# A change to a kernel

A Trainium2 kernel in Tile. Each change is traced through the code before it is run; then its result is given, and at the end why.

## The inputs

From the reference program:

~~~python
D_MODEL = 1024
BATCH = 1
SEQ = 256
DEPTH = 2
HEAD_DIM = 64
ATT_HEADS = D_MODEL // 128
ATT_WIDTH = ATT_HEADS * HEAD_DIM
DILATED_CONFIGS = ((128, 1), (512, 4), (2048, 16))
BLOCK = 128
ROPE_THETA = 10000.0
RWKV_HEAD = 64
RWKV_HEADS = D_MODEL // 128
RWKV_WIDTH = RWKV_HEADS * RWKV_HEAD
DECAY_LORA = 64
AAA_LORA = 64
GATE_LORA = 128
RWKV_COLS = 3 * RWKV_WIDTH + DECAY_LORA + AAA_LORA + GATE_LORA
GMLP_CHUNK = 128
GMLP_GROUPS = 8
GMLP_WIDTH = D_MODEL // 2
GMLP_GROUP_DIM = GMLP_WIDTH // GMLP_GROUPS
N_BRANCH = 3
IN_COLS = 3 * ATT_WIDTH + RWKV_COLS + 2 * GMLP_WIDTH + N_BRANCH * D_MODEL
D_FF = 2816
CONV_WIDTH = 3
RMS_EPS = 1e-6
LN_EPS = 1e-5
GN_EPS = 64e-5
N_HEADS = 8
KV_HEADS = 2
GROUP = N_HEADS // KV_HEADS
Q_DIM = N_HEADS * HEAD_DIM
KV_DIM = KV_HEADS * HEAD_DIM
WINDOW = 128
NUM_BUCKETS = 32
MAX_DISTANCE = 128
CONV_DIM = 512
CONV_WIDTH_2 = 31
N_BRANCHES = 2
GATE_DIM = N_BRANCHES * D_MODEL
PLE_DIM = 256
NEG_INF = -1e9
def setup_inputs(seed=0):
    out = dict(first_inputs(seed))
    for name, value in second_inputs(seed + 1).items():
        if name != "x":
            out[name + "_2"] = value
    return out
def setup_inputs(seed=0):
    import zlib
    import numpy as np
    out = dict(_drawn_inputs(seed))
    spreads = {}
    factors = {'norm_mix': 3.244,
     'rwkv_w_up': 8.0,
     'rwkv_a0': 8.0,
     'rwkv_k_k': 6.893,
     'rwkv_k_a': 5.451,
     'rwkv_gn_w': 8.0,
     'rwkv_gn_b': 8.0,
     'gmlp_ln_g': 8.0,
     'gmlp_ln_b': 8.0,
     'gmlp_b_s': 6.561,
     'ffn_conv_b': 8.0,
     'rel_bias_2': 8.0,
     'norm_ffn1_2': 5.476,
     'norm_mix_2': 6.201,
     'q_norm_2': 8.0,
     'k_norm_2': 8.0,
     'sink_2': 8.0,
     'conv_b_2': 12.279,
     'conv_ln_g_2': 20.535,
     'conv_ln_b_2': 20.197,
     'norm_ffn2_2': 6.141,
     'norm_pe_2': 64.0}
    for name, (base, spread) in spreads.items():
        noise = np.random.default_rng([zlib.crc32(name.encode()), seed]).standard_normal(out[name].shape)
        drawn = base * np.exp(spread * noise) if base else spread * noise
        out[name] = __import__('jax').numpy.asarray(drawn.astype(out[name].dtype))
    for name, factor in factors.items():
        out[name] = (out[name] * factor).astype(out[name].dtype)
    return out
~~~

## The kernel

This version passes the check below. Parts that the changes do not touch are left out, as marked.

~~~python
from contextlib import ExitStack
import math
import numpy as np
import concourse.bass as bass
import concourse.tile as tile
from concourse import mybir
F32 = mybir.dt.float32
F32R = mybir.dt.float32r
AF = mybir.ActivationFunctionType
ALU = mybir.AluOpType
AX = mybir.AxisListType
PSUM = bass.MemoryType.PSUM
DRAM = bass.MemoryType.DRAM
MUL, ADD, SUB, MAX = ALU.mult, ALU.add, ALU.subtract, ALU.max
S = 256
D = 1024
NF = 22
DEPTH = 2
NT = 511
C1 = -0.5 * math.exp(-0.5)
ADA_EVERY = 0.65
PTAPS = 8
PBANKS = (4, 2, 2)
PACE = 0.25
VA = {}
VB = {}
def _cols(table, spec):
    at = 0
    for name, n in spec:
        table[name] = at
        at += n
    return at
NVA = _cols(VA, [("norm_mix", 8), ("norm_ffn", 8), ("mu", 14), ("w0", 4), ("a0", 4), ("k_k", 4), ("k_a", 4),
                 ("r_k", 4), ("gn_w", 4), ("gn_b", 4), ("cw0", 22), ("cw1", 22), ("cw2", 22), ("cb", 22), ("ada", 48), ("ln_g", 4), ("ln_b", 4)])
NVB = _cols(VB, [("norm_ffn1", 8), ("norm_mix", 8), ("norm_ffn2", 8), ("norm_pe", 8), ("qn", 4), ("kn", 1),
                 ("cw", 124), ("cb", 4), ("lg", 4), ("lb", 4)])
CA = {}
NCA = _cols(CA, [("ident", 128), ("blk", 128), ("blk2", 2), ("smask", 128), ("lev", 384), ("eye", 64), ("scan", 256),
                 ("cos", 256), ("sin", 256), ("lnc", 384), ("causal", 128)])
class K:
    def __init__(self, tc, ctx, ins):
        self.tc, self.nc, self.ins = tc, tc.nc, ins
        E = ctx.enter_context
        self.const = E(tc.tile_pool(name="const", bufs=1))
        self.xp = E(tc.tile_pool(name="xp", bufs=9))
        self.hp = E(tc.tile_pool(name="hp", bufs=17))
        self.wk = E(tc.tile_pool(name="wk", bufs=5))
        self.pm = E(tc.tile_pool(name="pm", bufs=PBANKS[0], space=PSUM))
        self.pa = E(tc.tile_pool(name="pa", bufs=PBANKS[1], space=PSUM))
        self.pr = E(tc.tile_pool(name="pr", bufs=PBANKS[2], space=PSUM))
        self.dr = E(tc.tile_pool(name="dr", bufs=1, space=DRAM))
        self.n = 0
        self.bg = []
        self.due = 0.0
        self.wps = []
        self.turn = {"raw": 0, "split": 0}
        nc = self.nc
        self.ones = self.const.tile([128, 128], F32, name="ones")
        nc.vector.memset(self.ones, 1.0 / D)
        self.cols = {}
        self.ca = self.const.tile([128, NCA], F32, name="ca")
    def load_ident(self):
        self.nc.sync.dma_start(self.ca[:, :128], self.ins["ca"][:, :128])
    def load_consts(self):
        m = CA["cos"]
        self.nc.sync.dma_start(self.ca[:, 128:m], self.ins["ca"][:, 128:m])
        self.nc.sync.dma_start(self.ca[:, m:], self.ins["ca"][:, m:])
    def c(self, name, n):
        return self.ca[:, CA[name]:CA[name] + n]
    def k(self, value):
        if value not in self.cols:
            t = self.const.tile([128, 1], F32, name=f"k{len(self.cols)}")
            self.nc.vector.memset(t, value)
            self.cols[value] = t
        return self.cols[value]
    def nm(self, p="t"):
        self.n += 1
        return f"{p}{self.n}"
    def x1(self):
        return self.xp.tile([128, S], F32, tag="x", name=self.nm("x"))
    def tmp(self, n=512):
        if n <= S:
            return self.wk.tile([128, S], F32, tag="t1", name=self.nm("t"), bufs=8)[:, :n]
        return self.wk.tile([128, 512], F32, tag="t2", name=self.nm("t"), bufs=4)[:, :n]
    def h1(self):
        return self.hp.tile([128, S], F32, tag="h", name=self.nm("h"))
    def ps(self):
        return self.pm.tile([128, 512], F32, tag="mm", name=self.nm("ps"))
    def rec(self):
        return self.pr.tile([128, 512], F32, tag="rec", name=self.nm("rec"))
    def aux(self):
        return self.pa.tile([128, 512], F32, tag="aux", name=self.nm("aux"))
    def ring(self, kind):
        pools = [(p, n) for p, nr, ns in self.wps for n in [nr if kind == "raw" else ns] if n]
        order = [(p, n) for r in range(max(n for _, n in pools)) for p, n in pools if r < n]
        i = self.turn[kind]
        self.turn[kind] += 1
        return order[i % len(order)]
    def wload(self, src, n):
        nc = self.nc
        step = 1024 if n % 1024 == 0 else 768
        parts = []
        for a in range(0, n, step):
            m = min(n - a, step)
            p, b = self.ring("raw")
            raw = p.tile([128, 1024], F32, tag="raw", bufs=b, name=self.nm("raw"))
            nc.sync.dma_start(raw[:, :m], src[:, a:a + m])
            p, b = self.ring("split")
            hi = p.tile([128, 1024], F32R, tag="hi", bufs=b, name=self.nm("hi"))
            lo = p.tile([128, 1024], F32R, tag="lo", bufs=b, name=self.nm("lo"))
            nc.scalar.copy(hi[:, :m], raw[:, :m])
            nc.vector.tensor_tensor(lo[:, :m], raw[:, :m], hi[:, :m], SUB)
            parts.append((hi, lo))
        self.tick()
        def get(c, w=128):
            i, o = c // step, c % step
            return parts[i][0][:, o:o + w], parts[i][1][:, o:o + w]
        return get
    def tick(self, step=ADA_EVERY):
        self.due += step
        while self.due >= 1:
            self.due -= 1
            if self.bg:
                self.bg.pop(0)()
    def weights(self, pool, raw, split):
        self.wps.append((pool, raw, split))
    def mm3(self, ps, w, x, first, last):
        mm = self.nc.tensor.matmul
        mm(ps, w[0], x[0], start=first, stop=False)
        mm(ps, w[0], x[1], start=False, stop=False)
        mm(ps, w[1], x[0], start=False, stop=last)
    def fpair(self, w, x, kt, cols, ps=None):
        ps = self.ps() if ps is None else ps
        for i, c in enumerate(cols):
            for k in range(kt):
                self.mm3(ps[:, i * S:(i + 1) * S], w(c + k * 128), x[k], k == 0, k == kt - 1)
        return ps
    def fmulti(self, ws, x, kt, cols):
        ps = [[self.ps()[:, :S], self.aux()[:, :S]] for _ in ws]
        for k in range(kt):
            for w, p in zip(ws, ps):
                for i, c in enumerate(cols):
                    self.mm3(p[i], w(c + k * 128), x[k], k == 0, k == kt - 1)
        return ps
    def tpair(self, w, x, tt):
        ps = self.ps()
        mm = self.nc.tensor.matmul
        sl = slice(tt * 128, tt * 128 + 128)
        for k in range(8):
            h, l = w(k * 256, 256)
            mm(ps[:, :256], x[k][0][:, sl], h, start=k == 0, stop=False)
            mm(ps[:, :256], x[k][1][:, sl], h, start=False, stop=False)
            mm(ps[:, :256], x[k][0][:, sl], l, start=False, stop=k == 7)
        return ps
    def split(self, src, scale=None, pool=None, tag="h", **kw):
        nc = self.nc
        pool = pool or self.hp
        h = pool.tile([128, S], F32R, tag=tag, name=self.nm("h"), **kw)
        l = pool.tile([128, S], F32R, tag=tag, name=self.nm("l"), **kw)
        if scale is None:
            nc.scalar.copy(h, src)
            nc.vector.tensor_tensor(l, src, h, SUB)
        else:
            nc.scalar.activation(h, src, AF.Copy, scale=scale)
            nc.vector.scalar_tensor_tensor(l, src, scale, h, MUL, SUB)
        return h, l
    def mean_sq(self, x, scale=None, tail=False):
        nc = self.nc
        acc, last = None, None
        for k in range(8):
# ... lines 171 to 173 left out
            else:
                nc.scalar.activation(sq, x[k], AF.Square, scale=scale[:, k:k + 1])
            if k == 7 and tail:
                last = sq
                break
            if acc is not None:
                nc.vector.tensor_tensor(sq, acc, sq, ADD)
            acc = sq
        ps = self.aux()
        parts = [acc] if last is None else [acc, last]
        for t in range(2):
# ... lines 185 to 187 left out
    def rms(self, x, spread=True, tail=False, both=False):
        r = self.inv_rms(self.mean_sq(x, None, tail))
        b = self.spread(r, spread)
        return (r, b) if both else b
    def inv_rms(self, ms):
        nc = self.nc
        r = self.wk.tile([128, 4], F32, tag="st", name=self.nm("rc"), bufs=4)[:, :2]
        nc.scalar.activation(r, ms, AF.Sqrt, bias=self.k(1e-6))
        nc.vector.reciprocal(r, r)
        return r
    def spread(self, r, copy=True):
        nc = self.nc
        ps = self.aux()
        for t in range(2):
            nc.tensor.matmul(ps[:, t * 128:t * 128 + 128], r[:, t:t + 1].to_broadcast([128, 128]), self.c("ident", 128), start=True, stop=True)
        if not copy:
            return ps[:, :S]
        o = self.wk.tile([128, S], F32, tag="rstd", name=self.nm("r"), bufs=2)
        nc.scalar.copy(o, ps[:, :S])
        return o
    def headsum(self, sq, n, ps=None):
        nc = self.nc
        ps = self.aux() if ps is None else ps
        for i in range(n):
            for t in range(2):
                o = (i * 2 + t) * 2
                nc.tensor.matmul(ps[:, o:o + 2], sq[:, i * S + t * 128:i * S + t * 128 + 128], self.c("blk2", 2), start=True, stop=True)
        return ps[:, :n * 4]
    def headback(self, r, i, ps):
        nc = self.nc
        for t in range(2):
            o = (i * 2 + t) * 2
            nc.tensor.matmul(ps[:, t * 128:t * 128 + 128], r[:, o * 64:o * 64 + 128], self.c("ident", 128), start=True, stop=True)
    def headrstd(self, sq, n, scale, eps, ps=None):
        nc = self.nc
        ps = self.headsum(sq, n, ps)
        m = n * 4
        v = self.wk.tile([128, 20], F32, tag="hr", name=self.nm("hv"), bufs=8)[:, :m]
        nc.vector.tensor_scalar(v, ps, scale, eps, MUL, ADD)
        r = self.wk.tile([128, 20], F32, tag="hr", name=self.nm("hr"), bufs=8)[:, :m]
        nc.scalar.sqrt(r, v)
        nc.vector.reciprocal(r, r)
        u = self.wk.tile([128, 20], F32, tag="hr", name=self.nm("hu"), bufs=8)[:, :m]
# ... lines 231 to 234 left out
        nc.vector.tensor_tensor(v3(w, m), r.unsqueeze(2).to_broadcast([128, m, 64]), u.unsqueeze(2).to_broadcast([128, m, 64]), MUL)
        return w
class Order:
    def __init__(self):
        self.now = 0.0
        self.live = []
        self.done = set()
    def add(self, name, gen, delay=0.5):
        self.live.append([self.now + delay, len(self.live), name, gen])
    def _step(self, e):
        try:
            e[0] = max(e[0], self.now - 2.0) + PACE * next(e[3])
        except StopIteration:
            self.live.remove(e)
            self.done.add(e[2])
    def advance(self, dt):
        self.now += dt
        while self.live:
            e = min(self.live, key=lambda q: q[0])
            if e[0] > self.now:
                break
            self._step(e)
    def finish(self, *names):
        while not all(n in self.done for n in names):
            e = min(self.live, key=lambda q: q[0])
            self.now = max(self.now, e[0])
            self._step(e)
def v3(t, a):
    return t.rearrange("p (a b) -> p a b", a=a)
def ada_task(G, l, f, mods, cact):
    def run():
        nc = G.nc
        p, b = G.ring("raw")
        raw = p.tile([128, D], F32, tag="raw", bufs=b, name=G.nm("raw"))
        nc.sync.dma_start(raw, G.ins["w_ada"][l, f // 2, :, (f % 2) * D:(f % 2) * D + D])
        nc.vector.scalar_tensor_tensor(raw, raw, 1.0, cact, MUL, MUL, accum_out=mods[f // 8][:, f % 8:f % 8 + 1])
    return run
class LayerA:
    def __init__(self, G, l, pool, cact, first=None, late=None):
        nc = G.nc
        self.G, self.l = G, l
        self.pool = p = pool
        self.vec = p.tile([128, NVA], F32, tag="vec", name=G.nm("vec"))
        nc.sync.dma_start(self.vec, G.ins["va"][l])
        self.mods = [p.tile([128, 8], F32, tag=f"mod{i}", name=G.nm("mod")) for i in range(6)]
        self.lora = p.tile([128, 512], F32, tag="lora", name=G.nm("lora"), bufs=1)
        self.gup = p.tile([128, 512], F32, tag="gup", name=G.nm("gup"), bufs=1)
        if first is None:
            self.load_small()
        else:
            for n, j in enumerate((0, 4, 1, 5, 2, 6, 3, 7)):
                if n == 6:
                    late()
                raw = first.tile([128, 2, D], F32, tag="ada", bufs=8, name=G.nm("raw"))
                nc.sync.dma_start(raw, v3(G.ins["w_ada"][l, j], 2))
                for h in range(2):
                    f = 2 * j + h
                    nc.vector.scalar_tensor_tensor(raw[:, h, :], raw[:, h, :], 1.0, cact, MUL, MUL, accum_out=self.mods[f // 8][:, f % 8:f % 8 + 1])
        G.bg += [ada_task(G, l, f, self.mods, cact) for f in range(0 if first is None else 16, 48)]
    def load_small(self):
        G = self.G
        G.nc.sync.dma_start(self.lora, G.ins["lora"][self.l])
        G.nc.sync.dma_start(self.gup, G.ins["g_up"][self.l])
    def col(self, name, i=0):
        return self.vec[:, VA[name] + i:VA[name] + i + 1]
    def cols(self, name, n):
        return self.vec[:, VA[name]:VA[name] + n]
def mod_cols(G, L, i, norm):
    nc = G.nc
    sh = L.pool.tile([128, 8], F32, tag=f"sh{i}", name=G.nm("sh"))
    a = L.pool.tile([128, 8], F32, tag=f"am{i}", name=G.nm("am"))
    at = VA["ada"] + 24 * i
    for k in range(0, 8, 2):
        c = slice(k, k + 2)
        nc.vector.tensor_tensor(sh[:, c], L.mods[3 * i][:, c], L.vec[:, at + k:at + k + 2], ADD)
        nc.vector.tensor_tensor(a[:, c], L.mods[3 * i + 1][:, c], L.vec[:, at + 8 + k:at + 10 + k], ADD)
        nc.vector.scalar_tensor_tensor(a[:, c], a[:, c], 1.0, L.vec[:, VA[norm] + k:VA[norm] + k + 2], ADD, MUL)
    return a, sh
def gate_cols(G, L, i, factor):
    nc = G.nc
    g = L.pool.tile([128, 8], F32, tag=f"gt{i}", name=G.nm("gt"))
    nc.vector.tensor_tensor(g, L.mods[3 * i + 2], L.vec[:, VA["ada"] + 24 * i + 16:VA["ada"] + 24 * i + 24], ADD)
    if factor != 1.0:
        nc.vector.tensor_scalar(g, g, factor, None, MUL)
    return g
def modulated(G, x, a, sh):
    nc = G.nc
    r = G.rms(x, False, True)
    out = []
    for k in range(8):
        t = G.tmp(S)
        nc.vector.tensor_tensor(t, x[k], r, MUL)
        nc.scalar.activation(t, t, AF.Identity, scale=a[:, k:k + 1], bias=sh[:, k:k + 1])
        out.append(G.split(t))
    return out
def halves(ps):
    return ps if isinstance(ps, list) else [ps[:, :S], ps[:, S:]]
def shifted(G, L, ps, ids, mp, tag, bufs):
    nc = G.nc
    z = mp.tile([128, 2, S], F32, tag=tag, name=G.nm("z"), bufs=bufs)
    for i, f in enumerate(ids):
        p = halves(ps)[i]
        nc.scalar.activation(z[:, i, :], p, AF.Copy, scale=L.omm[:, f:f + 1])
        nc.vector.scalar_tensor_tensor(z[:, i, 1:], p[:, :S - 1], L.col("mu", f), z[:, i, 1:], MUL, ADD)
    return z
BUFS = dict(P=1, iP=1, kkn=1, kp=1, BK=1, AR=2, bv=2, uv=8, SA=1, SR=2, BT=2, AT=2, Q=4, R=2, X=2, Y=2, W=2, ST=3, y=2)
def rwkv_pair(G, L, mp, p, zk, zr, zv, zwa, tw, sg, out, O):
    while p and f"inv{p - 1}" not in O.done:
        yield 0.5
    nc = G.nc
    mm = nc.tensor.matmul
    act = nc.scalar.activation
    tt = nc.vector.tensor_tensor
# ... lines 348 to 350 left out
    def big(tag, shape):
        return mp.tile([128] + shape, F32, tag=tag, name=G.nm(tag), bufs=BUFS[tag])
    def ch(t):
        return t.rearrange("p (c j) -> p c j", j=64)
    th = G.tmp(S)
    ps = G.rec()
# ... lines 357 to 367 left out
    ps = G.rec()
# ... lines 369 to 377 left out
    rin = G.wk.tile([128, 20], F32, tag="hr", name=G.nm("rin"), bufs=8)[:, :4]
# ... lines 379 to 384 left out
    ps = G.rec()
# ... lines 386 to 395 left out
    BK = big("BK", [2, 4, 64])
# ... lines 397 to 399 left out
    AR = big("AR", [4, 2, 64])
# ... lines 401 to 403 left out
    Pe = G.wk.tile([128, 4], F32, tag="Pe", name=G.nm("Pe"), bufs=2)
# ... lines 405 to 408 left out
    ps = G.rec()
# ... lines 410 to 414 left out
    UV = [big("uv", [128]) for _ in range(4)]
    ps = G.rec()
# ... lines 417 to 422 left out
    def stack(c):
        return BK[:, c // 2, 2 * (c % 2):2 * (c % 2) + 2, :]
    SA, SR = big("SA", [2, 4, 64]), big("SR", [2, 4, 64])
    for h in range(2):
        bs = 64 * h
        ps = G.rec()
# ... lines 429 to 434 left out
    BT = big("BT", [4, 128])
    ps = G.rec()
# ... lines 437 to 440 left out
    WV = big("W", [2, 128])
    ps = G.rec()
# ... lines 443 to 449 left out
    AT = big("AT", [4, 64])
    at = AT.rearrange("p (h t) j -> p h t j", t=2)
    nc.vector.tensor_copy(at[64:128], SA[64:128, :, 0::2, :])
    nc.vector.tensor_copy(at[0:64], SA[0:64, :, 1::2, :])
    def lev(m):
        return G.ca[:, CA["lev"] + 64 * m:CA["lev"] + 64 * m + 64].unsqueeze(1).to_broadcast([128, 4, 64])
    yield 0.6
    Q = big("Q", [4, 64])
    tt(Q, AT, lev(0), MUL)
    tt(Q, Q, G.c("eye", 64).unsqueeze(1).to_broadcast([128, 4, 64]), ADD)
    for m in range(1, 6):
        yield 0.7
        R = big("R", [4, 64])
        nc.vector.transpose(R.rearrange("p a b -> p (a b)"), Q.rearrange("p a b -> p (a b)"))
        X = big("X", [4, 64])
        tt(X, AT, lev(m), MUL)
        yield 0.6
        ps = G.rec()
        for g in range(4):
            for bs in (0, 64):
                mm(ps[bs:bs + 64, g * 64:g * 64 + 64], X[bs:bs + 64, g, :], R[bs:bs + 64, g, :], start=True, stop=True)
        yield 0.7
        Y = big("Y", [S])
        nc.scalar.copy(Y, ps[:, :S])
        yield 0.5
        ps = G.rec()
        for g in range(4):
            for bs in (0, 64):
# ... lines 478 to 481 left out
        Q = nQ
        if m == 3:
            O.done.add(f"inv{p}")
    yield 0.5
    y = big("y", [S])
    ST = None
    for c in range(4):
        bu = 64 if c % 2 == 0 else 0
        U = UV[c]
        Wc = WV[bu:bu + 64, c // 2, :]
        if ST is not None:
            for h in range(2):
                bs = 64 * h
                psw = G.rec()
                mm(psw[bu:bu + 64, 0:64], AR[bs:bs + 64, c, 0, :], ST[bs:bs + 64, :], start=True, stop=True)
                yield 0.4
                tt(Wc[:, bs:bs + 64], psw[bu:bu + 64, 0:64], Wc[:, bs:bs + 64], ADD)
        yield 0.4
        psu = G.rec()
        for h in range(2):
            bs = 64 * h
# ... lines 503 to 506 left out
        if c < 3:
            pss = G.rec()
            for h in range(2):
                bs = 64 * h
# ... lines 511 to 515 left out
            else:
                tt(nST, pss[:, :64], ST, ADD)
                ts(nST, nST, Pe[:, c:c + 1], None, MUL)
        psy = G.rec()
        for h in range(2):
            bs = 64 * h
            o = psy[bs:bs + 64, 0:64]
            mm(o, U[:, bs:bs + 64], SR[:, h, c, :], start=True, stop=ST is None)
            if ST is not None:
                mm(o, ST[bs:bs + 64, :], AR[bs:bs + 64, c, 1, :], start=False, stop=True)
        yield 0.4
        nc.scalar.copy(y[:, c * 64:c * 64 + 64], psy[:, :64])
        if c < 3:
            ST = nST
    ps = G.rec()
    mm(ps[:, :S], G.c("blk", 128), y, start=True, stop=True)
    yield 0.8
# ... lines 533 to 535 left out
    yield 0.8
    r = G.headrstd(sq, 1, 1.0 / 64, 64e-5, G.rec())
    yield 1.2
    ps = G.rec()
    G.headback(r, 0, ps[:, :S])
    yield 0.6
    tt(y, y, ps[:, :S], MUL)
    stt(y, y, L.col("gn_w", p), bv, MUL, ADD)
    ps = G.rec()
    mm(ps[:, :S], L.gup[:, p * 128:p * 128 + 128], sg, start=True, stop=True)
    yield 0.8
    o = mp.tile([128, S], F32, tag="yr", name=G.nm("yr"), bufs=4)
    stt(o, y, L.col("gn_b", p), ps[:, :S], ADD, MUL)
    out[p] = o
def rope(G, mp, ps):
    nc = G.nc
    tt = nc.vector.tensor_tensor
    rot = G.tmp()
    for q, s in ((0, 32), (32, 0), (64, 96), (96, 64)):
        nc.scalar.copy(rot[q:q + 32, :], ps[s:s + 32, :])
    qk = mp.tile([128, 512], F32, tag="qk", name=G.nm("qk"), bufs=2)
    tt(v3(qk, 2), v3(ps, 2), G.c("cos", S).unsqueeze(1).to_broadcast([128, 2, S]), MUL)
    tt(v3(rot, 2), v3(rot, 2), G.c("sin", S).unsqueeze(1).to_broadcast([128, 2, S]), MUL)
    tt(qk, qk, rot, ADD)
    return qk
def attention_a(G, mp, qk, V, pair, out):
    nc = G.nc
    mm = nc.tensor.matmul
    tt = nc.vector.tensor_tensor
    ident = G.c("ident", 128)
    scs, pts = [], []
    parts = ((0, 0, 128), (1, 128, 384))
    for hh in range(2):
        bs = 64 * hh
        sp = G.aux()
        mm(sp[:, 0:128], qk[bs:bs + 64, 0:128], qk[bs:bs + 64, 256:384], start=True, stop=True)
        mm(sp[:, 128:384], qk[bs:bs + 64, 128:256], qk[bs:bs + 64, 256:512], start=True, stop=True)
        yield 0.7
        sc = G.tmp(384)
        nc.vector.scalar_tensor_tensor(sc, sp[:, :384], 0.125, G.c("lnc", 384), MUL, ADD)
        st = G.wk.tile([128, 4], F32, tag="st", name=G.nm("st"), bufs=4)
        for q, a, b in parts:
            nc.vector.tensor_reduce(st[:, q:q + 1], sc[:, a:b], AX.X, MAX, negate=True)
            nc.scalar.activation(sc[:, a:b], sc[:, a:b], AF.Exp, bias=st[:, q:q + 1], accum_out=st[:, 2 + q:3 + q])
        scs.append((sc, st))
    yield 1.8
    for sc, st in scs:
        nc.vector.reciprocal(st[:, 2:4], st[:, 2:4])
        for q, a, b in parts:
            nc.scalar.activation(sc[:, a:b], sc[:, a:b], AF.Copy, scale=st[:, 2 + q:3 + q])
    yield 1.0
    for sc, st in scs:
        tp = G.aux()
        for q in range(3):
            nc.tensor.transpose(tp[:, q * 128:q * 128 + 128], sc[:, q * 128:q * 128 + 128], ident)
        yield 0.5
        pt = G.tmp(384)
        nc.scalar.copy(pt, tp[:, :384])
        pts.append(pt)
    yield 0.6
    po = G.aux()
    for hh in range(2):
        bs = 64 * hh
        h = 2 * pair + hh
        pt = pts[hh]
        v0, v1 = V[0][:, h * 64:h * 64 + 64], V[1][:, h * 64:h * 64 + 64]
        mm(po[bs:bs + 64, 0:128], v0, pt[:, 0:128], start=True, stop=True)
        mm(po[bs:bs + 64, 128:256], v0, pt[:, 128:256], start=True, stop=False)
        mm(po[bs:bs + 64, 128:256], v1, pt[:, 256:384], start=False, stop=True)
    yield 0.6
    out[pair] = G.split(po[:, :S], pool=mp, tag="ys", bufs=9)
def mix_a(G, L, x, l, mp, pre, dbg=None):
    nc = G.nc
    mm = nc.tensor.matmul
    tt = nc.vector.tensor_tensor
# ... lines 611 to 615 left out
    L.omm = L.pool.tile([128, 14], F32, tag="omm", name=G.nm("omm"))
    nc.vector.tensor_scalar(L.omm, L.cols("mu", 14), -1.0, 1.0, MUL, ADD)
    L.half = L.pool.tile([128, 16], F32, tag="halfc", name=G.nm("halfc"))
    L.w0h, L.a0h, L.kah, L.okah = (L.half[:, 4 * i:4 * i + 4] for i in range(4))
# ... lines 620 to 623 left out
    L.lnb = L.pool.tile([128, 4], F32, tag="lnb", name=G.nm("lnb"))
    nc.vector.tensor_scalar(L.lnb, L.cols("ln_b", 4), float(D), None, MUL)
    L.rkblk = []
    for p in range(4):
        t = mp.tile([128, 128], F32, tag=f"rkb{p}", name=G.nm("rkb"))
        nc.vector.tensor_scalar(t, G.c("blk", 128), 64.0, L.col("r_k", p), MUL, MUL)
        L.rkblk.append(t)
    def pair(i):
        return G.fpair(G.wload(w_in[l, i], 2048), h, 8, (0, 1024))
    O = Order()
    cost = 5.2
    first = G.fmulti(pre or [G.wload(w_in[l, i], 2048) for i in (12, 6)], h, 8, (0, 1024))
    zg = shifted(G, L, first[0], (12, 13), mp, "zg", 1)
# ... lines 637 to 641 left out
    nc.vector.tensor_scalar(sg, sg, 0.5, 0.5, MUL, ADD)
    yr, ya, yg = [None] * 4, [None] * 4, [None] * 4
    zkr, zv = {}, {}
    V = [mp.tile([128, 512], F32, tag="V", name=G.nm("V"), bufs=2) for _ in range(2)]
    gv = []
    gu = []
    def z_kr(p):
        zkr[p] = shifted(G, L, pair(6 + p) if p else first[1], (4 + p, p), mp, "zkr", 3)
        O.advance(cost)
    def z_v(j):
        z = shifted(G, L, first[2] if j == 0 and len(first) > 2 else pair(10 + j), (8 + 2 * j, 9 + 2 * j), mp, "zv", 1)
        zv[2 * j], zv[2 * j + 1] = z[:, 0, :], z[:, 1, :]
        O.advance(cost)
    def start(p):
        O.add(f"r{p}", rwkv_pair(G, L, mp, p, zkr[p][:, 0, :], zkr[p][:, 1, :], zv[p], zwa, tw, sg, yr, O), 1.0)
    def values(i):
        w = G.wload(w_in[l, 4 + i], 2048)
        for t in range(2):
            ps = G.tpair(w, h, t)
            nc.scalar.copy(V[t][:, i * 256:i * 256 + 256], ps[:, :256])
            O.advance(cost / 2)
    def heads(i):
        qk = rope(G, mp, pair(i))
        O.add(f"a{i}", attention_a(G, mp, qk, V, i, ya), 2.5)
        O.advance(cost)
    def gmlp_v():
        gv.extend(mp.tile([128, 512], F32, tag="V", name=G.nm("gv"), bufs=2) for _ in range(2))
        for i in range(2):
            w = G.wload(w_in[l, 15 + i], 2048)
            for t in range(2):
                ps = G.tpair(w, h, t)
                act(gv[t][:, i * 256:i * 256 + 256], ps[:, :256], AF.Gelu_apprx_tanh)
                O.advance(cost / 2)
    def gmlp_u(i):
        u = mp.tile([128, 2, S], F32, tag="qk", name=G.nm("gu"), bufs=2)
        act(u, v3(pair(13 + i), 2), AF.Gelu_apprx_tanh)
        gu.append(u)
        O.advance(cost)
    def gmlp_bias():
        tt(ws, ws, G.c("causal", 128).unsqueeze(1).to_broadcast([128, 8, 128]), MUL)
        yield 1.5
        for p in range(4):
            ps = G.aux()
            for g in range(2):
                mm(ps[:, g * 128:g * 128 + 128], G.ones, ws[:, 2 * p + g, :], start=True, stop=True)
            yield 0.7
            for g in range(2):
                o = bsp[64 * g:64 * g + 64, p, :]
                stt(o, ps[64 * g:64 * g + 64, g * 128:g * 128 + 128], L.lnb[64 * g:64 * g + 64, p:p + 1], o, MUL, ADD)
    def gmlp_norm(t):
        st = G.wk.tile([128, 6], F32, tag="bn", name=G.nm("bn"), bufs=2)
        nc.vector.bn_stats(st, gv[t])
        ag = G.wk.tile([128, 4], F32, tag="ag", name=G.nm("ag"), bufs=2)
        nc.vector.bn_aggr(ag[:, 0:2], st)
        yield 1.0
        act(ag[:, 2:3], ag[:, 1:2], AF.Sqrt, bias=G.k(1e-5))
        yield 0.5
        nc.vector.reciprocal(ag[:, 2:3], ag[:, 2:3])
        nc.vector.tensor_scalar(gv[t], gv[t], ag[:, 0:1], ag[:, 2:3], SUB, MUL)
    def gmlp_out():
        for p in range(4):
            ps = G.aux()
            for t in range(2):
                for g in range(2):
                    mm(ps[64 * g:64 * g + 64, t * 128:t * 128 + 128], gv[t][:, (2 * p + g) * 64:(2 * p + g) * 64 + 64],
                       ws[:, 2 * p + g, :], start=True, stop=True)
            yield 0.8
            s = G.tmp(S)
            stt(v3(s, 2), v3(ps[:, :S], 2), L.col("ln_g", p), bsp[:, p, :].unsqueeze(1).to_broadcast([128, 2, 128]), MUL, ADD)
            tt(s, s, gu[p // 2][:, p % 2, :], MUL)
            yg[p] = G.split(s, pool=mp, tag="ys", bufs=9)
    merged = [None] * 4
    def gates(n):
        out = []
        for dp in range(4):
            g = mp.tile([128, 512], F32, tag="gate", name=G.nm("gate"), bufs=4)
            act(g, pair(17 + 4 * n + dp), AF.Tanh, scale=0.5)
            out.append(g)
            O.advance(cost)
        return out
    def branch(n, y, gate):
        for dp in range(4):
            if dp % 2 == 0:
                w = G.wload(G.ins["w_branch"][l, n, dp // 2], 2048)
            ps = G.fpair(w, y, 4, ((dp % 2) * 1024, (dp % 2) * 1024 + 512))
            if merged[dp] is None:
                merged[dp] = mp.tile([128, 512], F32, tag="mg", name=G.nm("mg"), bufs=4)
                stt(merged[dp], gate[dp], 1.0, ps, ADD, MUL)
            else:
                stt(gate[dp], gate[dp], 1.0, ps, ADD, MUL)
                tt(merged[dp], merged[dp], gate[dp], ADD)
            O.advance(cost / 2)
# ... lines 734 to 743 left out
    ws = mp.tile([128, 8, 128], F32, tag="ws", name=G.nm("ws"), bufs=1)
    nc.sync.dma_start(ws, G.ins["w_s"][l])
    bsp = mp.tile([128, 4, 128], F32, tag="bsp", name=G.nm("bsp"), bufs=1)
# ... lines 747 to 753 left out
    heads(3)
    O.add("gb", gmlp_bias())
    gate = gates(0)
    O.finish("a0", "a1", "a2", "a3")
    branch(0, ya, gate)
    gmlp_v()
    O.add("n0", gmlp_norm(0))
    O.add("n1", gmlp_norm(1))
    gmlp_u(0)
    gmlp_u(1)
# ... lines 764 to 788 left out
def down(G, s, w_out, evac):
    out = []
    for d in range(8):
        ps = G.ps()
        for c in range(2):
            w = G.wload(w_out[d, c], 11 * 128)
            for k in range(11):
                G.mm3(ps[:, :S], w(k * 128), s[c * 11 + k], c + k == 0, c == 1 and k == 10)
        o = G.x1()
        evac(d, o, ps[:, :S])
        out.append(o)
    return out
def ffn_a(G, L, x, l, mp):
# ... lines 802 to 807 left out
    for f in range(NF):
        ps = first[f] if f < 2 else G.fpair(G.wload(G.ins["ffn_up"][l, f], 2048), h, 8, (0, 1024))
        a, g = halves(ps)
        t = G.tmp(S)
        nc.scalar.activation(t, a, AF.Identity, scale=L.col("cw2", f), bias=L.col("cb", f))
        stt(t[:, 1:], a[:, :S - 1], L.col("cw1", f), t[:, 1:], MUL, ADD)
        stt(t[:, 2:], a[:, :S - 2], L.col("cw0", f), t[:, 2:], MUL, ADD)
        nc.scalar.activation(t, t, AF.Gelu_apprx_tanh)
        nc.vector.tensor_tensor(t, t, g, MUL)
        s.append(G.split(t, pool=mp, tag="s", bufs=46))
    gt = gate_cols(G, L, 1, 1.0)
    return down(G, s, G.ins["ffn_down"][l], lambda d, o, ps: stt(o, ps, gt[:, d:d + 1], x[d], MUL, ADD))
class LayerB:
    def __init__(self, G, l, pool):
        nc = G.nc
        self.vec = pool.tile([128, NVB], F32, tag="vecb", name=G.nm("vec"))
        nc.sync.dma_start(self.vec, G.ins["vb"][l])
        self.sink = pool.tile([128, 8], F32, tag="sink", name=G.nm("sink"))
        nc.sync.dma_start(self.sink, G.ins["sink"][l].to_broadcast([128, 8]))
    def col(self, name, i=0):
        return self.vec[:, VB[name] + i:VB[name] + i + 1]
def norm_b(G, L, x, norm):
    xs = [G.split(x[k], L.col(norm, k)) for k in range(8)]
    return xs, G.rms(x)
# ... lines 832 to 836 left out
        ps = G.fpair(G.wload(w_in[f], 2048), xs, 8, (0, 1024))
# ... lines 838 to 842 left out
        s.append(G.split(sg, pool=mp, tag="s", bufs=46))
    return down(G, s, w_out, lambda d, o, ps: nc.vector.scalar_tensor_tensor(o, ps, 0.5, x[d], MUL, ADD))
def bias_rows(G, pool):
    nc = G.nc
    oh = pool.tile([33, 512], F32, tag="oh", name="onehot")
    nc.sync.dma_start(oh, G.ins["onehot"])
    rel = pool.tile([33, 8], F32, tag="rel", name="rel")
    nc.vector.memset(rel, -1e9)
    nc.sync.dma_start(rel[0:32, :], G.ins["rel_bias"])
    sk = G.dr.tile([8, 128, 512], F32, name="skew")
    ps = G.aux()
    nc.tensor.matmul(ps[0:8, :], rel, oh, start=True, stop=True)
    t = pool.tile([8, 512], F32, tag="ohb", name="ohb")
# ... lines 856 to 858 left out
def bias_table(G, pool, sk):
    bias = pool.tile([128, 8, 2, 256], F32, tag="bias", name="bias")
    for q in range(2):
        src = bass.AP(tensor=sk.tensor, offset=sk.offset + 127 + (128 if q == 0 else 0), ap=[[511, 128], [128 * 512, 8], [1, 256]])
        G.nc.sync.dma_start(bias[:, :, q, :], src)
    return bias
def attention_b(G, mp, qn, kn, V, bias, sink, j, out):
    nc = G.nc
    mm = nc.tensor.matmul
    tt = nc.vector.tensor_tensor
    act = nc.scalar.activation
    ident = G.c("ident", 128)
    scs, pts = [], []
    for kv in range(2):
        bs = 64 * kv
        h = 4 * kv + j
        sp = G.aux()
        for q in range(2):
            mm(sp[:, q * S:(q + 1) * S], qn[bs:bs + 64, q * 128:q * 128 + 128], kn[bs:bs + 64, :], start=True, stop=True)
        yield 0.6
        sc = mp.tile([128, 512], F32, tag="sc", name=G.nm("sc"), bufs=4)
        nc.vector.scalar_tensor_tensor(sc, sp, 0.125, bias[:, h, :, :].rearrange("p a b -> p (a b)"), MUL, ADD)
        st = G.wk.tile([128, 8], F32, tag="stb", name=G.nm("st"), bufs=4)
        nc.vector.tensor_reduce(st[:, 0:2], v3(sc, 2), AX.X, MAX)
        nc.vector.tensor_scalar(st[:, 0:2], st[:, 0:2], sink[:, h:h + 1], -1.0, MAX, MUL)
        for q in range(2):
            act(sc[:, q * S:(q + 1) * S], sc[:, q * S:(q + 1) * S], AF.Exp, bias=st[:, q:q + 1], accum_out=st[:, 2 + q:3 + q])
        act(st[:, 4:6], st[:, 0:2], AF.Exp, bias=sink[:, h:h + 1])
        scs.append((sc, st))
    yield 2.5
    for sc, st in scs:
        tt(st[:, 2:4], st[:, 2:4], st[:, 4:6], ADD)
        nc.vector.reciprocal(st[:, 2:4], st[:, 2:4])
        for q in range(2):
            act(sc[:, q * S:(q + 1) * S], sc[:, q * S:(q + 1) * S], AF.Copy, scale=st[:, 2 + q:3 + q])
    yield 1.5
    for sc, st in scs:
        tp = G.aux()
        for q in range(2):
            for t in range(2):
                nc.tensor.transpose(tp[:, t * S + q * 128:t * S + q * 128 + 128], sc[:, q * S + t * 128:q * S + t * 128 + 128], ident)
        yield 0.5
        pt = mp.tile([128, 512], F32, tag="pt", name=G.nm("pt"), bufs=2)
        nc.scalar.copy(pt, tp)
        pts.append(pt)
    yield 0.8
    po = G.aux()
    for kv in range(2):
        bs = 64 * kv
        for t in range(2):
            mm(po[bs:bs + 64, :S], V[t][:, bs:bs + 64], pts[kv][:, t * S:(t + 1) * S], start=t == 0, stop=t == 1)
    yield 0.9
    out[j] = G.split(po[:, :S], pool=mp, tag="ysb", bufs=16)
def mix_b(G, L, x, l, mp, bias, dbg=None):
    nc = G.nc
    mm = nc.tensor.matmul
    tt = nc.vector.tensor_tensor
    stt = nc.vector.scalar_tensor_tensor
    act = nc.scalar.activation
    ident = G.c("ident", 128)
    O = Order()
    cost = 5.2
    xs = [G.split(x[k], L.col("norm_mix", k)) for k in range(8)]
    rc, r = G.rms(x, both=True)
    rb = r.unsqueeze(1).to_broadcast([128, 2, S])
    cwh = L.pool.tile([128, 124], F32, tag="cwh", name=G.nm("cwh"))
    nc.vector.tensor_scalar(cwh, L.vec[:, VB["cw"]:VB["cw"] + 124], 0.5, None, MUL)
    lh = L.pool.tile([128, 8], F32, tag="lh", name=G.nm("lh"))
    nc.vector.tensor_scalar(lh, L.vec[:, VB["lg"]:VB["lg"] + 8], 0.5, None, MUL)
    def pair(i):
        return G.fpair(G.wload(G.ins["w_in_2"][l, i], 2048), xs, 8, (0, 1024))
    r4 = mp.tile([128, 8], F32, tag="r4", name=G.nm("r4"))
    nc.vector.tensor_copy(v3(r4[:, 0:4], 2), rc.unsqueeze(2).to_broadcast([128, 2, 2]))
    tt(r4[:, 4:8], r4[:, 0:4], r4[:, 0:4], MUL)
    def headnorm(sq, n):
        ps = G.headsum(sq, n)
        yield 0.8
        m = n * 4
        v, w, u = (G.wk.tile([128, 20], F32, tag="hr", name=G.nm("hv"), bufs=8)[:, :m] for _ in range(3))
# ... lines 938 to 948 left out
        return o
    qs = []
    V = []
    ya = [None] * 4
    def heads():
        for t in range(2):
            ps = G.aux()
            nc.tensor.transpose(ps[:, :128], qs[2][:, 1, t * 128:t * 128 + 128], ident)
            v = mp.tile([128, 128], F32, tag="Vb", name=G.nm("V"), bufs=2)
            act(v, ps[:, :128], AF.Copy, scale=rc[:, t:t + 1])
            V.append(v)
        for i in (2, 0, 1):
            n = 2 if i < 2 else 1
            sq = G.tmp(n * S)
            nc.scalar.square(sq, qs[i][:, :n, :].rearrange("p a b -> p (a b)"))
            yield 1.0
            w = yield from headnorm(sq, n)
            yield 0.6
            ps = G.aux()
            for m in range(n):
                G.headback(w, m, ps[:, m * S:(m + 1) * S])
            yield 0.8
            for m in range(n):
                stt(qs[i][:, m, :], qs[i][:, m, :], L.col("qn", 2 * i + m) if i < 2 else L.col("kn"), ps[:, m * S:(m + 1) * S], MUL, MUL)
            if i < 2:
                for j in (2 * i, 2 * i + 1):
                    O.add(f"h{j}", attention_b(G, mp, qs[j // 2][:, j % 2, :], qs[2][:, 0, :], V, bias, L.sink, j, ya), 0.6 + 4.0 * (j % 2))
    for i in (2, 0, 1):
        q = mp.tile([128, 2, S], F32, tag="q", name=G.nm("q"), bufs=3)
        nc.scalar.copy(q.rearrange("p a b -> p (a b)"), pair(i))
        qs.append(q)
        O.advance(cost)
    qs = qs[1:] + qs[:1]
    O.add("q", heads(), 0.5)
    cy = [None] * 4
    pmu = []
    def conv(i, t):
        act(t[:, S:], t[:, S:], AF.Tanh, scale=0.5)
        cp = mp.tile([128, S + 30], F32, tag="cp", name=G.nm("cp"), bufs=3)
# ... lines 988 to 990 left out
        stt(cp[:, 15:S + 15], t[:, S:], 1.0, t[:, :S], ADD, MUL)
        dg = []
        yield 1.0
        ps = G.aux()
        for jj in range(PTAPS):
            d = mp.tile([128, 128], F32, tag="dg", name=G.nm("dg"), bufs=4)
            act(d, ident, AF.Copy, scale=cwh[:, jj * 4 + i:jj * 4 + i + 1])
            mm(ps[:, :S], d, cp[:, jj:jj + S], start=jj == 0, stop=jj == PTAPS - 1)
        yield 0.5 * PTAPS
        y = mp.tile([128, S], F32, tag="cy", name=G.nm("cy"), bufs=4)
        act(y, ps[:, :S], AF.Identity, bias=L.col("cb", i))
        for jj in range(PTAPS, 31):
            stt(y, cp[:, jj:jj + S], cwh[:, jj * 4 + i:jj * 4 + i + 1], y, MUL, ADD)
            yield 0.6
        cy[i] = y
    for i in range(4):
        t = mp.tile([128, 512], F32, tag="cvg", name=G.nm("t"), bufs=1)
        tt(v3(t, 2), v3(pair(3 + i), 2), rb, MUL)
        O.add(f"c{i}", conv(i, t), 0.6)
        O.advance(cost)
    gates = []
    for dp in range(8):
        g = mp.tile([128, 512], F32, tag="gateb", name=G.nm("gate"), bufs=8)
        tt(v3(g, 2), v3(pair(7 + dp), 2), rb, MUL)
        act(g, g, AF.Tanh, scale=0.5)
        gates.append(g)
        O.advance(cost)
    yc = [None] * 4
    def norm():
        ps = G.aux()
        for i in range(4):
            mm(ps[:, :S], G.ones, cy[i], start=i == 0, stop=i == 3)
        yield 0.6
        for i in range(4):
            stt(cy[i], ps[:, :S], -2.0, cy[i], MUL, ADD)
        ps = G.aux()
        for i in range(4):
            sq = G.tmp(S)
            nc.scalar.square(sq, cy[i])
            mm(ps[:, :S], G.ones, sq, start=i == 0, stop=i == 3)
        yield 2.0
        rs = mp.tile([128, S], F32, tag="crs", name=G.nm("crs"), bufs=1)
        act(rs, ps[:, :S], AF.Sqrt, scale=2.0, bias=G.k(1e-5))
        yield 0.5
        nc.vector.reciprocal(rs, rs)
        for i in range(4):
            stt(cy[i], cy[i], lh[:, i:i + 1], rs, MUL, MUL)
            th = G.tmp(S)
            act(th, cy[i], AF.Tanh, bias=lh[:, 4 + i:5 + i])
            act(cy[i], cy[i], AF.Identity, bias=lh[:, 4 + i:5 + i])
            yield 0.6
            stt(cy[i], th, 1.0, cy[i], ADD, MUL)
            yc[i] = G.split(cy[i], pool=mp, tag="ysb", bufs=16)
    O.finish("h0", "h1", "h2", "h3", "c0", "c1", "c2", "c3")
    O.add("n", norm())
    for dp in range(4):
        if dp % 2 == 0:
            w = G.wload(G.ins["w_mix"][l, 0, dp // 2], 2048)
        m = gates[dp]
        stt(m, m, 1.0, G.fpair(w, ya, 4, ((dp % 2) * 1024, (dp % 2) * 1024 + 512)), ADD, MUL)
        O.advance(cost / 2)
    O.finish("n")
# ... lines 1053 to 1071 left out
def pe_b(G, L, x, l, mp, last):
    nc = G.nc
    tt = nc.vector.tensor_tensor
# ... lines 1075 to 1078 left out
    pt = mp.tile([128, 2, S], F32, tag="pT", name=G.nm("pT"), bufs=1)
# ... lines 1080 to 1083 left out
    for dp in range(4):
        ps = G.fpair(wp, pp, 2, (dp * 512, dp * 512 + 256))
        t = mp.tile([128, 512], F32, tag="pj", name=G.nm("pj"), bufs=4)
# ... lines 1087 to 1090 left out
        ps = G.fpair(G.wload(G.ins["w_gate"][l, dp], 2048), xs, 8, (0, 1024))
# ... lines 1092 to 1102 left out
def build(tc, ins, outs, stages="AB", depth=DEPTH, dbg=None):
    with ExitStack() as ctx:
        G = K(tc, ctx, ins)
        G.outs = outs
        nc = G.nc
        G.weights(ctx.enter_context(tc.tile_pool(name="wpa", bufs=1)), 3, 4)
        x = []
        G.load_ident()
        LB = nf = sk = pre = None
        def load_x():
            for k in range(8):
                t = G.x1()
                nc.sync.dma_start(t, ins["x"][:, k, :])
                x.append(t)
        if "A" in stages:
            with tc.tile_pool(name="la", bufs=2) as lp, tc.tile_pool(name="lc", bufs=1) as lc:
                cact = lc.tile([128, D], F32, name="cact")
                pre = []
                def load_w(i):
                    pre.append(G.wload(ins["w_in"][0, i], 2048))
                with tc.tile_pool(name="st", bufs=1) as sp:
                    G.weights(sp, 3, 2)
                    crow = sp.tile([1, D], F32, name="crow")
# ... lines 1126 to 1134 left out
                    L = [LayerA(G, 0, lp, cact, sp, lambda: load_w(10))]
# ... lines 1136 to 1138 left out
                for l in range(depth):
                    with tc.tile_pool(name=f"ma{l}", bufs=1) as mp:
                        x = mix_a(G, L[l], x, l, mp, pre, dbg)
                        pre = None
                    with tc.tile_pool(name=f"fa{l}", bufs=1) as mp, tc.tile_pool(name=f"wxa{l}", bufs=1) as wx:
# ... lines 1144 to 1146 left out
                        if l == 0:
                            sk = bias_rows(G, mp)
                            LB = LayerB(G, 0, G.const)
                            nf = G.const.tile([128, 16], F32, name="nf")
# ... lines 1151 to 1154 left out
        else:
            load_x()
            G.load_consts()
            with tc.tile_pool(name="la", bufs=1) as lp:
                sk = bias_rows(G, lp)
            LB = LayerB(G, 0, G.const)
# ... lines 1161 to 1166 left out
        lp = ctx.enter_context(tc.tile_pool(name="lb", bufs=1))
        G.weights(ctx.enter_context(tc.tile_pool(name="wpb", bufs=1)), 3, 2)
        for l in range(depth):
            if l:
                LB = LayerB(G, l, lp)
            LB.pool = lp
            with tc.tile_pool(name=f"fb1{l}", bufs=1) as mp:
                if l == 0 and "A" in stages:
# ... lines 1175 to 1177 left out
                    t = G.wk.tile([128, 4], F32, tag="st", name=G.nm("rc"), bufs=4)
# ... lines 1179 to 1191 left out
            with tc.tile_pool(name=f"mb{l}", bufs=1) as mp:
                x = mix_b(G, LB, x, l, mp, bias, dbg)
            with tc.tile_pool(name=f"fb2{l}", bufs=1) as mp:
                xs, r = norm_b(G, LB, x, "norm_ffn2")
                x = ffn_b(G, xs, r, x, ins["ffn2_in"][l], ins["ffn2_out"][l], mp)
            with tc.tile_pool(name=f"pe{l}", bufs=1) as mp:
                x = pe_b(G, LB, x, l, mp, l == depth - 1)
def _feat(v):
    v = np.asarray(v)
    return np.swapaxes(v.reshape(v.shape[:-1] + (-1, 128)), -1, -2)
def _tok(x):
    return np.ascontiguousarray(x.T.reshape(-1, 128, x.shape[0]).transpose(1, 0, 2))
def _tiles(w):
    L, k, f = w.shape
    return w.reshape(L, k // 128, 128, f // 128, 128).transpose(0, 3, 2, 1, 4)
def _pairs(t):
    L, n, _, kt, _ = t.shape
    return np.ascontiguousarray(t.reshape(L, n // 2, 2, 128, kt, 128).transpose(0, 1, 3, 2, 4, 5)).reshape(L, n // 2, 128, -1)
def _down(w):
    L = w.shape[0]
    return np.ascontiguousarray(w.reshape(L, 2, 11, 128, 8, 128).transpose(0, 4, 1, 3, 2, 5)).reshape(L, 8, 2, 128, 1408)
def _up(w):
    t = _tiles(w)
    t = np.stack([t[:, :NF], t[:, NF:]], axis=2)
    return np.ascontiguousarray(t.transpose(0, 1, 3, 2, 4, 5)).reshape(w.shape[0], NF, 128, 2048)
def _consts():
    c = np.zeros((128, NCA), np.float32)
    def put(name, v):
        c[:, CA[name]:CA[name] + v.shape[1]] = v
# ... lines 1221 to 1243 left out
def _onehot():
    rel = np.arange(NT) - 255
    n = np.abs(rel)
    nf = np.maximum(n, 1).astype(np.float32)
    large = 8 + (np.log(nf / np.float32(8)) / np.float32(math.log(16)) * np.float32(8)).astype(np.int32)
    large = np.minimum(large, 15)
    b = np.where(rel > 0, 16, 0) + np.where(n < 8, n, large)
    b = np.where(n <= 128, b, 32)
    oh = np.zeros((33, 512), np.float32)
    oh[b, np.arange(NT)] = 1.0
    oh[32, 511] = 1.0
    return oh
def arrays(**i):
    i = {k: np.asarray(v) for k, v in i.items()}
    L = DEPTH
# ... lines 1259 to 1269 left out
    def tm(a):
        return i["w_in"][:, :, a:a + 256].reshape(L, 8, 128, 256).transpose(0, 2, 1, 3).reshape(L, 128, 2048)
# ... lines 1272 to 1287 left out
    qn = np.repeat(rep(b["q_norm"]), 4, axis=2)
# ... lines 1289 to 1306 left out
def kernel(**inputs):
    import concourse.bacc as bacc
    from concourse.bass_utils import run_bass_kernel_spmd
    nc = bacc.Bacc("TRN2", target_bir_lowering=False, num_devices=1)
    host = {f"in_{k}": np.ascontiguousarray(v) for k, v in arrays(**inputs).items()}
    ins = {k[3:]: nc.dram_tensor(k, v.shape, mybir.dt.from_np(v.dtype), kind="ExternalInput").ap() for k, v in host.items()}
    out = nc.dram_tensor("out_0", (128, 8, S), F32, kind="ExternalOutput").ap()
    with tile.TileContext(nc) as tc:
        build(tc, ins, {"out": out})
    r = run_bass_kernel_spmd(nc, [host], core_ids=[0])
    got = r.results[0]["out_0"]
    return np.ascontiguousarray(got.transpose(1, 0, 2).reshape(D, S).T).reshape(1, S, D)
~~~

## The check

Each version is built for the chip and then run in the instruction-level simulator with its race detector on. The run must end, and the outputs must be finite and agree with the reference within bounds. A version can fail by a data race, a semaphore race, a deadlock, NaN or inf, wrong values, a read of memory that it has not written, or a refusal by the build. The simulator fills memory that was never written with NaN and refuses most reads of bytes that still belong to an earlier tile. Tile gives a tile its slot at its first write; tiles of one tag take their slots in the order in which the code first writes them, while other ready work may be reordered; a deadlock over slots is found when the kernel is built. The race detector takes semaphore waits and drains, with what follows from them, as order. Queue order serves between TensorE's matmuls and transposes, except in the row-tile case below; on another engine it does not order a compute instruction's write after an earlier compute instruction's read, whatever the distance. It also counts as data races, when nothing orders them, two engines on one PSUM bank and 32-partition quadrant, reads included; two matmuls from different row tiles of one tiling mode into one bank and quadrant; and two Pool instructions in which different Q7 cores both read or both write the same 16 partitions, the cores being counted from each operand's start partition. A wait on an engine's compute instruction covers its earlier compute instructions. Most reads of SBUF or PSUM bytes last written under another tensor's name are refused, padding included.

## Change 1, to the kernel above

~~~diff
--- before.py
+++ after.py
@@ -21,7 +21,7 @@
 ADA_EVERY = 0.65
 PTAPS = 8
 PBANKS = (4, 2, 2)
-PACE = 0.25
+PACE = (0.3, 0.5)
 VA = {}
 VB = {}
 def _cols(table, spec):
@@ -235,7 +235,8 @@
         nc.vector.tensor_tensor(v3(w, m), r.unsqueeze(2).to_broadcast([128, m, 64]), u.unsqueeze(2).to_broadcast([128, m, 64]), MUL)
         return w
 class Order:
-    def __init__(self):
+    def __init__(self, pace):
+        self.pace = pace
         self.now = 0.0
         self.live = []
         self.done = set()
@@ -243,7 +244,7 @@
         self.live.append([self.now + delay, len(self.live), name, gen])
     def _step(self, e):
         try:
-            e[0] = max(e[0], self.now - 2.0) + PACE * next(e[3])
+            e[0] = max(e[0], self.now - 2.0) + self.pace * next(e[3])
         except StopIteration:
             self.live.remove(e)
             self.done.add(e[2])
@@ -630,7 +631,7 @@
         L.rkblk.append(t)
     def pair(i):
         return G.fpair(G.wload(w_in[l, i], 2048), h, 8, (0, 1024))
-    O = Order()
+    O = Order(PACE[0])
     cost = 5.2
     first = G.fmulti(pre or [G.wload(w_in[l, i], 2048) for i in (12, 6)], h, 8, (0, 1024))
     zg = shifted(G, L, first[0], (12, 13), mp, "zg", 1)
@@ -916,7 +917,7 @@
     stt = nc.vector.scalar_tensor_tensor
     act = nc.scalar.activation
     ident = G.c("ident", 128)
-    O = Order()
+    O = Order(PACE[1])
     cost = 5.2
     xs = [G.split(x[k], L.col("norm_mix", k)) for k in range(8)]
     rc, r = G.rms(x, both=True)
@@ -991,7 +992,7 @@
         stt(cp[:, 15:S + 15], t[:, S:], 1.0, t[:, :S], ADD, MUL)
         dg = []
         yield 1.0
-        ps = G.aux()
+        ps = G.rec()
         for jj in range(PTAPS):
             d = mp.tile([128, 128], F32, tag="dg", name=G.nm("dg"), bufs=4)
             act(d, ident, AF.Copy, scale=cwh[:, jj * 4 + i:jj * 4 + i + 1])
@@ -1017,13 +1018,13 @@
         O.advance(cost)
     yc = [None] * 4
     def norm():
-        ps = G.aux()
+        ps = G.rec()
         for i in range(4):
             mm(ps[:, :S], G.ones, cy[i], start=i == 0, stop=i == 3)
         yield 0.6
         for i in range(4):
             stt(cy[i], ps[:, :S], -2.0, cy[i], MUL, ADD)
-        ps = G.aux()
+        ps = G.rec()
         for i in range(4):
             sq = G.tmp(S)
             nc.scalar.square(sq, cy[i])
~~~

### Trace

1. Hunks in order.
   - `PACE` becomes `(0.3, 0.5)`, a Python tuple.
   - `Order.__init__` stores `self.pace`, and `_step` multiplies by it.
   - `mix_a` builds `Order(PACE[0])`: 0.25 becomes 0.3.
   - `mix_b` builds `Order(PACE[1])`: 0.25 becomes 0.5.
   - `conv` moves its tap accumulator from tag `aux` (2 banks) to tag `rec` (2 banks).
   - `norm` moves its two accumulators the same way. No shape, index or SBUF size changes.

2. Names and operands. Both printed `Order(` sites pass a pace, and `_step` reads no global. `rec()` returns `[128, 512]` F32 in PSUM, like `aux()`, so `act(y, ps[:, :S], ...)` and `stt(cy[i], ps[:, :S], -2.0, cy[i], ...)` keep one PSUM input each. `PBANKS` is unchanged, at 4 + 2 + 2 = 8 banks. The first matmul still has `start=jj == 0` or `start=i == 0`. The Trainium skill says that such a matmul clears the written bits of its bank and quadrants, so no older `rec` sum enters. Closed.

3. Can three convs hold `rec` tiles that block one another? Pass 1 of a conv yields 1.0, then allocates and writes `ps`, then yields 4.0. The tile's only later need is `act(y, ...)` into `cy` (4 slots, 4 convs). No other slot stands between, so any waiting conv is served. `norm` reads its first `ps` before it writes the second. Closed.

4. The slower pace makes convs overlap more: 23 taps at 0.6·0.5 = 0.3 each. An advance moves `now` by 5.2, but the clamp `self.now - 2.0` leaves about seven steps. conv0 starts in the first advance and takes about 7 taps in each of the next three; conv3 starts in the fourth. Its `cp` is the fourth of 3 slots and waits for conv0's last taps, which come later in the code. Does that close a cycle? Those taps are `stt` on `cp` and `y`, with no new tile, and ready work may be reordered ahead. `dg` is filled and used without a yield inside the loop. Closed.

5. `mix_a` at 0.3: attention's yields sum to 0.7·2 + 1.8 + 1.0 + 0.5·2 + 0.6 + 0.6 = 6.4, or 1.92. It is added at 2.5, clamped to 3.2 after the add, and ends at 5.12 of 5.2. An attention therefore completes inside one `advance(cost)`, and two do not interleave. `rwkv_pair` pair p+1 still waits for `inv{p}`. No fault is found in the printed part.

6. `attention_b` allocates under three tight tags: `aux` 2, `sc` 4, `pt` 2. Each attention writes `sp` (aux), then `sc` from it; the `sc` is released only by its `tp` transposes, which need `aux`. Suspicion: can two `sp` tiles sit in both `aux` slots, waiting for an `sc` slot whose release needs a later `tp`? The order must be run by hand.

7. Three empty advances give now = 15.6. `heads` is added at 16.1. Part of `headnorm` is left out, so yields there beyond the printed 0.8 are unknown; the count uses the printed ones.
   - Advance to 20.8: steps of `heads` lead to 19.3, 19.7, 20.0, 20.4; the k head ends and the next `sq` leads to 20.9.
   - Advance to 26.0: clamp 24.0, then 24.4, 24.7, 25.1. At 25.1 h0 is added at 26.6 and h1 at 26.0 + 4.6 = 30.6.
   - Advance to 31.2: `heads` ends and adds h2 at 31.8 and h3 at 35.8.

8. In the advance to 31.2 (clamp 29.2), h0 steps to 29.5, 29.8, 31.05, 31.8: sc1 and sc2 written, exponentials scaled. h1 steps from 30.6 to 30.9 (sp3), then writes sc3 and sp4 and lands at 31.2. Is that later than `now`? In doubles, six additions of 5.2 give about 31.2 − 0.7e-15. 26 + 4.6 rounds to 30.6 + 1.4e-15, and two additions of 0.3 give 31.2 + 2.8e-15. `e[0] > self.now` holds, so h1 breaks off before sc4.

9. Advance to 36.4 (clamp 34.4):
   - h1 at 31.2 writes sc4, next 34.4 + 1.25 = 35.65.
   - h0 at 31.8: tp1, next 34.65. h2 at 31.8: sp5, next 34.7.
   - h0: tp2, next 34.9. h2: sc5 and sp6, next 35.0. h0: pt2, next 35.3. h2: sc6, next 36.25.
   - h0 at 35.3: po, then its split at 35.75.
   - h1 at 35.65: scaling only, next 36.4.
   - h3 at 35.8: sp7, next 36.1. h3 at 36.1: sc7 and sp8, next 36.4.
   - h1 reaches its first `tp` only at 36.4, after sp8.

10. Slots at that point: sc5 and sc6 took the places of sc1 and sc2, while sc3 and sc4 still await h1's `tp`. sc7 finds none free. sp7 holds one `aux` bank until sc7 reads it, and sp8 must be first-written before h1's `tp` and takes the other. sc8 follows sc7. h1's `tp` needs an `aux` bank, the banks need sc7, and sc7 needs h1's `tp`. h2's `tp` is later still. Moving conv to `rec` frees no bank here, because both are held by sp7 and sp8. The cycle is closed.

11. At pace 0.25 the same run has h0 added at now = 20.8. h1 steps 25.4, 25.55, 25.7, then 26.325, and transposes from 29.575, before h3's 30.6. Step 9's order does not arise there.

12. Sensitivity: if the hidden lines of `headnorm` yield more than about 0.8, `heads` slips one advance. Then the 36.4 comparison rounds the other way: h1 transposes at 40.35, before h3's sp7 at 41.0, and the cycle vanishes. The hidden part decides this and cannot be settled.

13. Weighing: the `rec` moves, the PSUM flags and the conv overlap all hold. The one fault found is the slot cycle over `aux` and `sc`, which the printed yields produce and which the build would find. The forecast is a deadlock, with real doubt left by the hidden yields.

Verdict before the run: it deadlocks (chance of passing: 45 in 100).

### Result

The version deadlocked.

~~~text
DeadlockException: Deadlock detected!
Tile sc3171_17277 (needed by I-17278, InstTensorScalarPtr from kernel.py::881) is waiting for a slot of tag 'sc' of pool 'mb0' (bufs=4); all of that tag's slots are held by sc3133_17079, sc3144_17163, sc3152_17199, sc3156_17215.
Tile aux3176_17307 (needed by I-17308, InstMatmult from kernel.py::900) is waiting for a slot of tag 'aux' of pool 'pa' (bufs=2); all of that tag's slots are held by aux3170_17271, aux3173_17285.
Tile hi3309_18211 (needed by I-18213, InstTensorCopy from kernel.py::111) is waiting for a slot of tag 'hi' of pool 'wpb' (bufs=2); all of that tag's slots are held by hi3266_17956, hi3293_18081.
Tile raw3349_18433 (needed by I-18434, InstDMACopy from kernel.py::107) is waiting for a slot of tag 'raw' of pool 'wpa' (bufs=3); all of that tag's slots are held by raw3305_18203, raw3329_18301, raw3339_18367.
Tile hi3306_18205 (needed by I-18207, InstTensorCopy from kernel.py::111) is waiting for a slot of tag 'hi' of pool 'wpa' (bufs=4); all of that tag's slots are held by hi3263_17950, hi3290_18075, hi3298_18139, hi3301_18145.
Tile raw3352_18439 (needed by I-18440, InstDMACopy from kernel.py::107) is waiting for a slot of tag 'raw' of pool 'wpb' (bufs=3); all of that tag's slots are held by raw3308_18209, raw3332_18307, raw3342_18373.
If the tiles on a line above must be live at the same time, raise bufs= for their tag or give some of them another tag.
  line 1315, in kernel: with tile.TileContext(nc) as tc:
~~~

## Trying a fix

Steps 9 and 10 found this fault. `sc3171_17277` is sc7; `sc3133`, `sc3144`, `sc3152` and `sc3156` are sc3 to sc6. `aux3170` and `aux3173` are sp7 and sp8, and `aux3176` is h1's first `tp`. The repair must stop attentions overlapping, whatever the pace.

~~~diff
--- before.py
+++ after.py
@@ -864,5 +864,7 @@
         G.nc.sync.dma_start(bias[:, :, q, :], src)
     return bias
-def attention_b(G, mp, qn, kn, V, bias, sink, j, out):
+def attention_b(G, mp, qn, kn, V, bias, sink, j, out, O):
+    while j and f"h{j - 1}" not in O.done:
+        yield 0.5
     nc = G.nc
     mm = nc.tensor.matmul
@@ -974,5 +976,5 @@
             if i < 2:
                 for j in (2 * i, 2 * i + 1):
-                    O.add(f"h{j}", attention_b(G, mp, qs[j // 2][:, j % 2, :], qs[2][:, 0, :], V, bias, L.sink, j, ya), 0.6 + 4.0 * (j % 2))
+                    O.add(f"h{j}", attention_b(G, mp, qs[j // 2][:, j % 2, :], qs[2][:, 0, :], V, bias, L.sink, j, ya, O), 0.6 + 4.0 * (j % 2))
     for i in (2, 0, 1):
         q = mp.tile([128, 2, S], F32, tag="q", name=G.nm("q"), bufs=3)
~~~

With h{j} gated on h{j-1}, every `tp` and `po` of one attention precedes the next `sp` in the code, so the four `sc` and two `pt` slots cannot close a cycle. No tile or byte is added. The names are added in order 0 to 3, and each waiting yield moves time forward, so `O.finish` ends. The remaining risk is a second slot cycle hidden by this one, likely around the convs or the left-out lines. Chance of passing: 88 in 100.

The patched version passed the check.

The pass confirms that the build completes and the outputs agree; the patched version was not run on a chip. The patch cures the fault for the check but adds more order than needed. "The repair must stop attentions overlapping" is too strong: to break this cycle, h1's transposes need only precede h3's scores. The attentions in `mix_b` no longer interleave in the code, though ready work may still be reordered. `attention_a` has no such gate and still relies on its pace.

## Why change 1 failed

The rule that decides the case is the one printed with the check: tiles of one tag are first written in code order, so a `tp` cannot pass an `sp` that the generators wrote earlier, however ready it is. Before the change only timing protected these lines: by step 11's count, which uses the printed yields alone, h1's transposes came before h3's first scores at pace 0.25.

On a chip. The build stops while the instructions are being ordered, so no program exists and nothing reaches a chip.

The trace in hindsight. The forecast was right. Steps 9 and 10 decided it and hold. Step 8's rounding claim is borne out: sc3133 and sc3144 have ten names between them, which fit `st`, sp4 and the eight names of a `cvg` tile, one pair load (six) and its `ps`. Step 7 rested on the left-out lines of `headnorm`, and step 12 named that doubt; the result fits step 7's schedule, not the slipped one. Step 4's conv overlap also used left-out lines; no `cp`, `dg` or `rec` appears in the message, and the patched version, which keeps conv and `norm` on `rec`, passed.

To carry over. When a change alters the pace at which generators interleave, run their schedule by hand and check, for each small tag, whether a later generator can take the last slots before an earlier one writes the tile that releases what it needs.
